# A change to a kernel

A Trainium2 kernel in raw Bass for eight cores. Each change is traced through the code before it is run; then its result is given, and at the end why.

## The inputs

From the reference program:

~~~python
D_MODEL = 1024
BATCH = 8
SEQ = 2048
DEPTH = 1
DEC_BATCH = 128
DEC_SEQ = 4
PAST_LEN = 16384
PAGE_SIZE = 128
D_CONV = D_MODEL
CONV_W = 31
D_POOL = D_MODEL
POOL_WINDOWS = (2, 4, 8, 16)
N_POOL_GROUPS = len(POOL_WINDOWS)
POOL_GROUP = D_POOL // N_POOL_GROUPS
MAX_POOL = max(POOL_WINDOWS)
D_FF = 4 * D_MODEL
N_MOD = 6
D_IN = 2 * D_CONV + D_POOL + 2 * D_MODEL
EPS = 1e-6
kernel_name = "conv_pool_gated_hybrid_step"
def setup_inputs(seed: int = 0) -> dict:
    key = jax.random.key(seed)
    ks = jax.random.split(key, 24)
    f32 = jnp.float32
    nrm = lambda k, shape, s: jax.random.normal(k, shape, f32) * s
    return {
        "x_prompt": nrm(ks[0], (BATCH, SEQ, D_MODEL), 1.0),
        "x_sample": nrm(ks[1], (DEC_BATCH, DEC_SEQ, D_MODEL), 1.0),
        "state_conv": nrm(ks[2], (DEPTH, DEC_BATCH, CONV_W - 1, D_CONV), 1.0),
        "state_pool": nrm(ks[3], (DEPTH, DEC_BATCH, MAX_POOL - 1, D_POOL), 1.0),
        "c_prompt": nrm(ks[4], (BATCH, D_MODEL), 1.0),
        "c_sample": nrm(ks[5], (DEC_BATCH, D_MODEL), 1.0),
        "w_ada": nrm(ks[6], (DEPTH, D_MODEL, N_MOD * D_MODEL), 0.5 * D_MODEL ** -0.5),
        "b_ada": nrm(ks[7], (DEPTH, N_MOD * D_MODEL), 0.01),
        "w_in": nrm(ks[8], (DEPTH, D_MODEL, D_IN), D_MODEL ** -0.5),
        "conv_w": nrm(ks[9], (DEPTH, CONV_W, D_CONV), CONV_W ** -0.5),
        "conv_b": nrm(ks[10], (DEPTH, D_CONV), 0.01),
        "ln_g": 1.0 + nrm(ks[11], (DEPTH, D_CONV), 0.05),
        "ln_b": nrm(ks[12], (DEPTH, D_CONV), 0.01),
        "w_conv_out": nrm(ks[13], (DEPTH, D_CONV, D_MODEL), D_CONV ** -0.5),
        "pool_mix": nrm(ks[14], (DEPTH, N_POOL_GROUPS, POOL_GROUP, POOL_GROUP), POOL_GROUP ** -0.5),
        "pool_scale": 1.0 + nrm(ks[15], (DEPTH, D_POOL), 0.05),
        "w_pool_out": nrm(ks[16], (DEPTH, D_POOL, D_MODEL), D_POOL ** -0.5),
        "w_out": nrm(ks[17], (DEPTH, D_MODEL, D_MODEL), D_MODEL ** -0.5),
        "w_ff1": nrm(ks[18], (DEPTH, D_MODEL, D_FF), D_MODEL ** -0.5),
        "w_ff2": nrm(ks[19], (DEPTH, D_FF, D_MODEL), D_FF ** -0.5),
        "final_g": 1.0 + nrm(ks[20], (D_MODEL,), 0.05),
    }
~~~

## The kernel

This version passes the check below. Parts that the changes do not touch are left out, as marked.

~~~python
import itertools
import numpy as np
from contextlib import ExitStack
import concourse.bass as bass
import concourse.mybir as mybir
from concourse.bass_utils import run_bass_kernel_spmd
F32 = mybir.dt.float32
BF16 = mybir.dt.bfloat16
AF = mybir.ActivationFunctionType
ALU = mybir.AluOpType
D = 1024
NCH = 8
SEQ = 2048
NT = 512
NTILES = SEQ // NT
NS = 16
LS = 4
NW = NS * LS
HC = 30
HP = 15
# ... lines 21 to 26 left out
SH1, SC1, G1, SH2, SC2, G2 = range(6)
CONV_B, LN_G, LN_B, FG = range(4)
# ... lines 29 to 37 left out
class Buf:
    __slots__ = ("name", "last_w", "readers")
    def __init__(self, name):
        self.name = name
        self.last_w = None
        self.readers = []
class Ins:
    __slots__ = ("eng", "fn", "deps", "sig", "cnt", "dma_key", "dma_val", "is_dma", "idx")
class Sched:
# ... lines 47 to 51 left out
    def op(self, eng, fn, reads=(), writes=(), dma_key=None, out_dma=False):
        ins = Ins()
        ins.eng = eng
        ins.fn = fn
        ins.sig = False
        ins.cnt = 0
        ins.is_dma = dma_key is not None
        ins.dma_key = dma_key
        ins.dma_val = 0
        ins.idx = len(self.q[eng])
        if ins.is_dma:
            v = self.dma_cnt.get(dma_key, 0) + 16
            self.dma_cnt[dma_key] = v
            ins.dma_val = v
        deps = {}
        for b in reads:
            if b.last_w is not None:
                deps[id(b.last_w)] = (b.last_w, True)
        for b in writes:
            if b.last_w is not None and id(b.last_w) not in deps:
                deps[id(b.last_w)] = (b.last_w, False)
            for r in b.readers:
                if id(r) not in deps:
                    deps[id(r)] = (r, False)
        final = []
        for d, raw in deps.values():
            if (not d.is_dma) and (not ins.is_dma) and d.eng == eng:
                if eng == "pe":
                    continue
                if not STRICT_SAME_ENGINE:
                    if not raw or ins.idx - d.idx >= SAFE_DIST:
                        continue
            final.append(d)
        ins.deps = final
        for b in reads:
            b.readers.append(ins)
        for b in writes:
            b.last_w = ins
            b.readers = []
        self.q[eng].append(ins)
        if out_dma:
            self.all_dma_out.append(ins)
        return ins
    def emit(self, stack):
# ... lines 96 to 114 left out
        for e in ENGS:
            n = (nsig[e] + EPOCH - 1) // EPOCH
            esems[e] = [stack.enter_context(nc.semaphore(f"s_{e}_{i}")) for i in range(max(n, 1))]
        dsems = {}
        for k in self.dma_cnt:
            dsems[k] = stack.enter_context(nc.semaphore("d_" + "_".join(str(x) for x in k)))
# ... lines 121 to 153 left out
def build_nc():
# ... lines 155 to 163 left out
    sconv = din("sconv", [NS, HC, D])
    spool = din("spool", [NS, HP, D])
# ... lines 166 to 176 left out
    ncs_old = dout("ncs_old", [NS, HC - LS, D])
    nps_old = dout("nps_old", [NS, HP - LS, D])
    ncs_new = dout("ncs_new", [128, NCH * NW])
    nps_new = dout("nps_new", [128, NCH * NW])
    with ExitStack() as st:
        S = Sched(nc)
        def sb(name, shape, dt=F32):
            return st.enter_context(nc.sbuf_tensor(name, list(shape), dt))
        def bufs(name, n):
            return [Buf(f"{name}{i}") for i in range(n)]
# ... lines 187 to 191 left out
        AW = HC + NT
        aext = sb("aext", [128, NCH, AW], BF16); aB = bufs("a", NCH)
        cf = sb("cf", [128, NCH, NT]); cfB = bufs("cf", NCH)
        pooled = sb("pooled", [128, NCH, NT], BF16); plB = bufs("pl", NCH)
        r2f = sb("r2f", [128, 32 * 512 + 256], BF16)
        sg32 = r2f[:].bitcast(F32)
        UW = NT + HP
        cuts = sorted({256 * i for i in range(33)} | {4096 + UW * i for i in range(9)} | {32 * 256 + 128})
        cutB = [(cuts[i], cuts[i + 1], Buf(f"sg{i}")) for i in range(len(cuts) - 1)]
        def segs(lo, hi):
            return [b for a, z, b in cutB if a < hi and z > lo]
        sgB = [segs(512 * i, 512 * (i + 1)) for i in range(17)]
        r2B = [segs(256 * i, 256 * (i + 1)) for i in range(32)]
        s_t = sb("s_t", [128, NCH, NT], BF16); sB = bufs("s", NCH)
        RINGS = {"q": (4, NT), "p": (4, NT + 16), "n": (3, NT)}
        tmps = {r: [(sb(f"t{r}{i}", [128, w]), Buf(f"t{r}{i}")) for i in range(n)] for r, (n, w) in RINGS.items()}
        accN = sb("accN", [128, NT]); accNB = Buf("accN")
        acc1 = sb("acc1", [128, NT]); acc1B = Buf("acc1")
# ... lines 210 to 216 stand in the diff
        scT = sb("scT", [128, NCH, NS + 1], BF16); scB = Buf("scT")
        cw = sb("cw_sb", [128, NCH, CW]); cwB = Buf("cw")
        vecs = sb("vecs", [128, 4, NCH]); vecB = Buf("vecs")
        psc = sb("psc_sb", [128, NCH]); pscB = Buf("psc")
        bT = sb("bT_sb", [128, 48]); bTB = Buf("bT")
        ident = sb("ident", [128, 128]); identB = Buf("ident")
        identb = sb("identb", [128, 128], BF16); identbB = Buf("identb")
        ones = sb("ones", [128, 128]); onesB = Buf("ones")
        oned = sb("oned", [128, 128]); onedB = Buf("oned")
        epst = sb("epst", [128, 1]); epsB = Buf("eps")
        invc = sb("invc", [128, 4, 16]); invB = Buf("invc")
        utail = sb("utail", [128, NCH, HP]); utB = bufs("ut", NCH)
        NSTAT = 6
        stat = [sb(f"stat{i}", [128, 4, 4]) for i in range(NSTAT)]; statB = bufs("stat", NSTAT)
        xs = sb("xs", [128, NCH, NW]); xsB = Buf("xs")
        hs = sb("hs", [128, NCH, NW], BF16); hsB = Buf("hs")
        cfs = sb("cfs", [128, NCH, NW]); cfsB = Buf("cfs")
        pls = sb("pls", [128, NCH, NW], BF16); plsB = Buf("pls")
# ... lines 235 to 255 left out
        def conv_banks(join):
            for i in CVB:
                assert i not in held and (i in lru) != join
                if join:
                    lru.append(i)
                else:
                    lru.remove(i)
        def get_ps(hold=False):
            i = next(b for b in lru if b not in held)
            lru.remove(i)
            lru.append(i)
            if hold:
                held.add(i)
            return psum[i], psB[i]
        def unhold(psb):
            i = psB.index(psb)
            held.discard(i)
            lru.remove(i)
            lru.append(i)
        def get_tmp(r):
            i = rr[r]; rr[r] = (i + 1) % RINGS[r][0]
            return tmps[r][i]
        def get_stat():
            i = rr["stat"]; rr["stat"] = (i + 1) % NSTAT
            return stat[i], statB[i]
        dg_live = set()
# ... lines 282 to 350 left out
        def mm(ps, pB, c0, c1, pairs):
            n = len(pairs)
            for i, (l, lB, r, rB) in enumerate(pairs):
                S.op("pe", lambda e, l=l, r=r, i=i: e.matmul(ps[:, c0:c1], lhsT=l, rhs=r, start=(i == 0), stop=(i == n - 1)),
                     reads=lB + rB, writes=[pB])
        def wcol(slot, k, c, ncols=512):
            return slot[:, k * ncols + c * 128:k * ncols + (c + 1) * 128]
# ... lines 358 to 365 left out
        for hf in range(2):
# ... lines 367 to 411 left out
        def sq_add(state, ap, b):
            if state["n"] == 0:
                state["n"] = 1
                state["first"] = (accN[:, :], accNB)
                S.op("act", lambda e: e.activation(out=accN[:, :], in_=ap, func=AF.Square), reads=[b], writes=[accNB])
                return
            t_, tB_ = get_tmp("q")
            S.op("act", lambda e: e.activation(out=t_[:, 0:NT], in_=ap, func=AF.Square), reads=[b], writes=[tB_])
            acc_add(state, accN, accNB, t_[:, 0:NT], tB_)
        def new_state():
            return {"n": 0, "first": None}
        def make_diag(rst, rB, np_=128, nq=4):
            d, dB = get_dgb()
            S.op("dve", lambda e: e.tensor_tensor(
                out=d[0:np_, 0:nq, 0:np_], in0=ident[0:np_, 0:np_].unsqueeze(1).to_broadcast([np_, nq, np_]),
                in1=rst.unsqueeze(2).to_broadcast([np_, nq, np_]), op=ALU.mult),
                reads=[identB, rB], writes=[dB])
            return d, dB
        def mean_bc(acc, aBuf):
            ps, pB = get_ps(hold=True)
            S.op("pe", lambda e: e.matmul(ps[:, 0:NT], lhsT=oned[:, :], rhs=acc[:, :], start=True, stop=True),
# ... lines 433 to 441 stand in the diff
            return ps, pB
        def mod_half(v, b):
            slot, slB, _ = use_block(("ada", ADA0 + 2 * v + b))
            ps, pB = get_ps()
            for cc in range(4):
                mm(ps, pB, cc * 17, (cc + 1) * 17, [(wcol(slot, k, cc), [slB], scT[:, k, :], [scB]) for k in range(NCH)])
            c0 = v * 8 + b * 4
            S.op("dve", lambda e: e.tensor_tensor(
                out=modT[:, c0:c0 + 4, :], in0=ps[:, 0:68].rearrange("p (c n) -> p c n", n=17),
                in1=bT[:, c0:c0 + 4].unsqueeze(2).to_broadcast([128, 4, 17]), op=ALU.add),
                reads=[pB, bTB], writes=[modB[v]])
            if v == G1:
                S.op("dve", lambda e: e.tensor_scalar(out=modT[:, c0:c0 + 4, :], in0=modT[:, c0:c0 + 4, :],
                                                      scalar1=0.5, scalar2=None, op0=ALU.mult), reads=[modB[v]], writes=[modB[v]])
            if v in (SC1, SC2):
                S.op("dve", lambda e: e.tensor_scalar(out=modT[:, c0:c0 + 4, :], in0=modT[:, c0:c0 + 4, :],
                                                      scalar1=1.0, scalar2=None, op0=ALU.add), reads=[modB[v]], writes=[modB[v]])
        def mcol(v, c):
            return modT[:, v * 8 + c, 0:1]
# ... lines 461 to 466 left out
        def s_rms():
# ... lines 468 to 475 left out
            st_, stB = get_stat()
# ... lines 477 to 486 left out
        def s_norm(dst, dstB, vsc, vsh):
            d, dB = yield from s_rms()
# ... lines 489 to 496 left out
        def s_pool():
# ... lines 498 to 520 left out
        def s_ln():
# ... lines 522 to 531 left out
            st_, stB = ln_small(ps, pB, NW, 1, 1)
# ... lines 533 to 540 left out
            S.op("dve", lambda e: e.tensor_tensor(out=cfs[:], in0=cfs[:], in1=vecs[:, LN_G, :].unsqueeze(2).to_broadcast([128, NCH, NW]),
                                                  op=ALU.mult), reads=[cfsB, vecB], writes=[cfsB])
            S.op("dve", lambda e: e.tensor_tensor(out=cfs[:], in0=cfs[:], in1=vecs[:, LN_B, :].unsqueeze(2).to_broadcast([128, NCH, NW]),
                                                  op=ALU.add), reads=[cfsB, vecB], writes=[cfsB])
            S.op("act", lambda e: e.activation(out=ss[:], in_=cfs[:], func=AF.Silu), reads=[cfsB], writes=[ssB])
        def s_resid(ps, pB, v):
            t_, tB_ = get_tmp("n")
            tv = t_[:, 0:NT].rearrange("p (c n) -> p c n", n=NW)
            S.op("dve", lambda e: e.tensor_tensor(out=v4(tv), in0=v4(psv(ps)), in1=mseq(v), op=ALU.mult), reads=[pB, modB[v]], writes=[tB_])
            S.op("dve", lambda e: e.tensor_tensor(out=xs[:], in0=xs[:], in1=tv, op=ALU.add), reads=[xsB, tB_], writes=[xsB])
        def load_x(t):
            for hf in range(2):
                S.op("sp", lambda e, hf=hf: e.dma_start(out=xT[t % 2][:, hf * 2048:(hf + 1) * 2048],
                                                        in_=xin[t][:, hf * 2048:(hf + 1) * 2048]),
                     writes=xTB[t % 2][4 * hf:4 * hf + 4] + (aesB if t == 1 else []), dma_key=("x", t % 2, hf))
        def norm1(t):
            b = t % 2
            sn = new_state()
            for j in range(NCH):
# ... lines 560 to 566 stand in the diff
                S.op("dve", lambda e, j=j, t_=t_: e.tensor_tensor(out=t_[:, 0:NT], in0=xch(b, j), in1=ps[:, 0:NT], op=ALU.mult),
                     reads=[xTB[b][j], pB], writes=[tB_])
                S.op("act", lambda e, j=j, t_=t_: e.activation(out=h[:, j, :], in_=t_[:, 0:NT], func=AF.Identity,
                                                               bias=mcol(SH1, j), scale=mcol(SC1, j)),
                     reads=[tB_, modB[SH1], modB[SC1]], writes=[hB[j]])
                if j in (1, 3, 5):
                    yield
# ... lines 574 to 580 stand in the diff
                S.op("dve", lambda e, j=j, t_=t_: e.tensor_tensor(out=t_[:, 0:NT], in0=xch(b, j), in1=ps[:, 0:NT], op=ALU.mult),
                     reads=[xTB[b][j], pB], writes=[tB_])
# ... lines 583 to 589 stand in the diff
            b = t % 2
            S.op("sp", lambda e: e.dma_start(out=yo[t][:, j0 * NT:j1 * NT], in_=xT[b][:, j0 * NT:j1 * NT]),
# ... lines 592 to 598 stand in the diff
                    S.op("dve", lambda e, j=j: e.scalar_tensor_tensor(out=xch(b, j), in0=xch(b, j), scalar=vecs[:, FG, j:j + 1],
                                                                      in1=ps[:, 0:NT], op0=ALU.mult, op1=ALU.mult),
                         reads=[xTB[b][j], vecB, pB], writes=[xTB[b][j]])
                    y_out(t, j, j + 1)
                unhold(pB)
                return
            for j in range(NCH):
                S.op("dve", lambda e, j=j: e.scalar_tensor_tensor(out=xch(b, j), in0=xch(b, j), scalar=vecs[:, FG, j:j + 1],
                                                                  in1=ps[:, 0:NT], op0=ALU.mult, op1=ALU.mult),
                     reads=[xTB[b][j], vecB, pB], writes=[xTB[b][j]])
                if j % 2 == 1:
                    y_out(t, j - 1, j + 1)
                    if j < 7:
                        yield
            unhold(pB)
        dgroups = []
        for t_ in range(NTILES):
# ... lines 616 to 636 left out
        def conv_taps_pe(t, j, ps, pB, ntap, sample=None):
# ... lines 638 to 652 left out
        def conv_evict(j, ps, pB, s1, s2):
            S.op("act", lambda e: e.activation(out=cf[:, j, :], in_=ps[:, 0:NT], func=AF.Identity,
                                               bias=vecs[:, CONV_B, j:j + 1], scale=1.0),
# ... lines 656 to 708 left out
        def ln_small(ps, pB, np_, nq, o2):
            st_, stB = get_stat()
# ... lines 711 to 713 left out
            S.op("act", lambda e: e.activation(out=st_[0:np_, 1, 0:nq], in_=st_[0:np_, 0, 0:nq], func=AF.Sqrt, bias=epst[0:np_, 0:1], scale=1.0),
                 reads=[stB, epsB], writes=[stB])
            S.op("dve", lambda e: e.reciprocal(out=st_[0:np_, 2, 0:nq], in_=st_[0:np_, 1, 0:nq]), reads=[stB], writes=[stB])
            S.op("dve", lambda e: e.scalar_tensor_tensor(out=st_[0:np_, 3, 0:nq], in0=ps[0:np_, 0:nq], scalar=-1.0, in1=st_[0:np_, 2, 0:nq],
                                                         op0=ALU.mult, op1=ALU.mult), reads=[pB, stB], writes=[stB])
            return st_, stB
        def ln(t):
            p1, p1B = mean_bc(acc1, acc1B)
            p2, p2B = mean_bc(acc2, acc2B)
            q_, qB_ = get_tmp("q")
            S.op("act", lambda e: e.activation(out=q_[:, 0:NT], in_=p1[:, 0:NT], func=AF.Square), reads=[p1B], writes=[qB_])
            S.op("dve", lambda e: e.tensor_tensor(out=p2[:, 0:NT], in0=p2[:, 0:NT], in1=q_[:, 0:NT], op=ALU.subtract),
                 reads=[p2B, qB_], writes=[p2B])
            yield
            rstd(p2, p2B, bcs[:], bcsB)
            unhold(p2B)
            yield
            for j in range(NCH):
# ... lines 732 to 738 stand in the diff
                     reads=[tB_, vecB], writes=[sB[j]] + (uxsB if t == 0 else []))
                if j < NCH - 1:
                    yield
            unhold(p1B)
        conv_state = {}
        def stage_A(t, hook):
            smp = t == 0
            bg["a"] = 0
            last = t == NTILES - 1
            for b in range(4):
                slot, slB, _ = use_block(("w", B_A + b))
                if smp:
                    sp_, spB = get_ps(hold=True)
                for jj in range(2):
                    j = 2 * b + jj
                    pg, pgB = get_ps()
                    mm(pg, pgB, 0, NT, [(wcol(slot, k, 2 * jj + 1), [slB], h[:, k, :], [hB[k]]) for k in range(NCH)])
# ... lines 756 to 770 left out
                    if smp and jj == 1:
                        unhold(spB)
                        j0 = 2 * b
                        t_, tB_ = get_tmp("n")
                        S.op("act", lambda e, sp_=sp_, t_=t_: e.activation(out=t_[:, 0:128], in_=sp_[:, 128:256], func=AF.Sigmoid),
                             reads=[spB], writes=[tB_])
                        S.op("dve", lambda e, sp_=sp_, t_=t_, j0=j0: e.tensor_tensor(
                            out=a32[:, j0 * NW:(j0 + 2) * NW], in0=sp_[:, 0:128], in1=t_[:, 0:128], op=ALU.mult),
                            reads=[spB, tB_], writes=[a32B])
                        S.op("dve", lambda e, j0=j0: e.tensor_copy(
                            out=aes[:, j0:j0 + 2, :, HC:HC + LS], in_=a32[:, j0 * NW:(j0 + 2) * NW].rearrange("p (c n t) -> p c n t", c=2, t=LS)),
                            reads=[a32B], writes=[aesB[b]])
                    bg["a"] = j + 1
                    if j == 1 and not smp:
                        bg["gen"] = conv_gen(t, new_state(), new_state())
                        bg["rate"] = 0.5
                        bg["credit"] = 0.0
                    if j >= 1:
# ... lines 789 to 794 stand in the diff
        def ue_bufs(i):
            return segs(4096 + i * UW, 4096 + (i + 1) * UW)
        PFIN = {3: 0, 6: 1, 8: 2, 10: 3, 12: 4, 13: 5, 14: 6, 15: 7}
        def pool_chain(j, g, w, ue, ueB, first):
            prev, pvB = ue, ueB
            d = 1
            two = []
            while d < w:
                lo = 2 * d - 1
                if len(two) < 2:
                    two.append(get_tmp("p"))
                nx, nxB = two[0] if (d in (1, 4)) else two[1]
                S.op("pool", lambda e, prev=prev, nx=nx, lo=lo, d=d: e.tensor_tensor(
                    out=nx[:, lo:UW], in0=prev[:, lo:UW], in1=prev[:, lo - d:UW - d], op=ALU.add), reads=pvB, writes=[nxB])
                prev, pvB = nx, [nxB]
                d *= 2
            yield
# ... lines 812 to 829 left out
        def stage_U(t, hook):
            chains = []
# ... lines 832 to 837 left out
            for i, j in enumerate(UORD):
                if i % 4 == 0:
                    slot, slB, _ = use_block(("w", B_U + i // 4))
# ... lines 841 to 874 left out
        def stage_G(t, gi, hook, chains=None):
            smp = t == 0
            bg["rate"] = 0.8
            base = B_GA if gi == 0 else B_GB
            if smp:
                sp_, spB = get_ps(hold=True)
            for j in range(NCH):
                if j % 4 == 0:
                    slot, slB, _ = use_block(("w", base + j // 4))
                pq, pqB = get_ps()
                mm(pq, pqB, 0, NT, [(wcol(slot, k, j % 4), [slB], h[:, k, :], [hB[k]]) for k in range(NCH)])
                ci = gi * 8 + j
                S.op("act", lambda e, ci=ci, pq=pq: e.activation(out=sg32[:, ci * 512:(ci + 1) * 512], in_=pq[:, 0:NT], func=AF.Tanh, scale=0.5),
                     reads=[pqB], writes=sgB[ci])
                if smp:
                    mm(sp_, spB, j * NW, (j + 1) * NW, [(wcol(slot, k, j % 4), [slB], hs[:, k, :], [hsB]) for k in range(NCH)])
                if chains is not None:
                    pool_turn(chains, 8 + j)
                pump(1.73)
                hook(j)
            if smp:
                unhold(spB)
                S.op("act", lambda e: e.activation(out=sgs[:, gi, :], in_=sp_[:, 0:512], func=AF.Tanh, scale=0.5), reads=[spB], writes=[sgsB[gi]])
# ... lines 898 to 919 left out
        def stage_PO(t, hook):
            smp = t == 0
            if smp:
                sp_, spB = get_ps(hold=True)
            for j in range(NCH):
                if j % 4 == 0:
                    if smp:
                        slot, slL, bmerged = merged[j // 4]
                    else:
                        slot, slB, _ = use_block(("w", B_PO + j // 4))
                        slL = [slB]
                pb_, pbB = get_ps()
                mm(pb_, pbB, 0, NT, [(wcol(slot, k, j % 4), slL, pooled[:, k, :], [plB[k]]) for k in range(NCH)])
                sgb = sg32[:, (8 + j) * 512:(9 + j) * 512]
                S.op("dve", lambda e, pb_=pb_, sgb=sgb: e.scalar_tensor_tensor(out=sgb, in0=sgb, scalar=1.0, in1=pb_[:, 0:NT], op0=ALU.add, op1=ALU.mult),
                     reads=[pbB] + sgB[8 + j], writes=sgB[8 + j])
                if smp:
                    mm(sp_, spB, j * NW, (j + 1) * NW, [(wcol(slot, k, j % 4), slL, pls[:, k, :], [plsB]) for k in range(NCH)])
                    if j % 4 == 3:
                        release(bmerged)
                hook(j)
            if smp:
                unhold(spB)
                S.op("dve", lambda e: e.scalar_tensor_tensor(out=sgs[:, 1, :], in0=sgs[:, 1, :], scalar=1.0, in1=sp_[:, 0:512], op0=ALU.add, op1=ALU.mult),
                     reads=[spB, sgsB[1]], writes=[sgsB[1]])
        def stage_CO(t, hook):
            smp = t == 0
            if smp:
                sp_, spB = get_ps(hold=True)
            for j in range(NCH):
                if j % 4 == 0:
                    slot, slB, _ = use_block(("w", B_CO + j // 4))
                pa_, paB = get_ps()
                mm(pa_, paB, 0, NT, [(wcol(slot, k, j % 4), [slB], s_t[:, k, :], [sB[k]]) for k in range(NCH)])
                sga = sg32[:, j * 512:(j + 1) * 512]
                S.op("dve", lambda e, pa_=pa_, sga=sga: e.scalar_tensor_tensor(out=sga, in0=sga, scalar=1.0, in1=pa_[:, 0:NT], op0=ALU.add, op1=ALU.mult),
                     reads=[paB] + sgB[j], writes=sgB[j])
                S.op("pool" if j < 6 else "dve", lambda e, j=j, sga=sga: e.tensor_tensor(out=pooled[:, j, :], in0=sga, in1=sg32[:, (8 + j) * 512:(9 + j) * 512],
                                                                    op=ALU.add), reads=sgB[j] + sgB[8 + j], writes=[plB[j]])
                if smp:
                    mm(sp_, spB, j * NW, (j + 1) * NW, [(wcol(slot, k, j % 4), [slB], ss[:, k, :], [ssB]) for k in range(NCH)])
                hook(j)
            if smp:
                unhold(spB)
                S.op("dve", lambda e: e.scalar_tensor_tensor(out=sgs[:, 0, :], in0=sgs[:, 0, :], scalar=1.0, in1=sp_[:, 0:512], op0=ALU.add, op1=ALU.mult),
                     reads=[spB, sgsB[0]], writes=[sgsB[0]])
                S.op("dve", lambda e: e.tensor_tensor(out=pls[:].rearrange("p c n -> p (c n)"), in0=sgs[:, 0, :], in1=sgs[:, 1, :], op=ALU.add),
                     reads=sgsB, writes=[plsB])
        def stage_O(t, hook):
# ... lines 969 to 973 left out
            for j in range(NCH):
                if j % 4 == 0:
                    slot, slB, _ = use_block(("w", B_O + j // 4))
# ... lines 977 to 988 left out
        def stage_F(t, smp):
            b = t % 2
            bg["rate"] = 0.97
            for jb in range(8):
                slot, slB, _ = use_block(("w", B_F1 + jb))
                if smp and jb % 2 == 0:
                    sp_, spB = get_ps(hold=True)
                for jj in range(4):
                    j = jb * 4 + jj
                    pf, pfB = get_ps()
# ... lines 999 to 1018 left out
            for j in range(NCH):
                slot, slB, _ = use_block(("w", B_F2 + j))
                pw, pwB = get_ps()
                for q in range(4):
                    for k in range(q * 8, q * 8 + 8):
                        S.op("pe", lambda e, k=k, pw=pw, slot=slot: e.matmul(
                            pw[:, 0:NT], lhsT=slot[:, k * 128:(k + 1) * 128], rhs=r2f[:, k * 512:(k + 1) * 512], start=(k == 0), stop=(k == 31)),
                            reads=[slB] + r2B[k], writes=[pwB])
                    pump(1.73)
                S.op("dve", lambda e, j=j, pw=pw: e.scalar_tensor_tensor(out=xch(b, j), in0=pw[:, 0:NT], scalar=mcol(G2, j), in1=xch(b, j),
                                                                         op0=ALU.mult, op1=ALU.add),
                     reads=[pwB, modB[G2], xTB[b][j]], writes=[xTB[b][j]])
                sq_add(sn, xch(b, j), xTB[b][j])
                if smp:
                    mm(sp_, spB, j * NW, (j + 1) * NW,
                       [(slot[:, k * 128:(k + 1) * 128], [slB], r2s[:, k * NW:(k + 1) * NW], [r2sB[k // 8]]) for k in range(32)])
            if smp:
                unhold(spB)
                s_resid(sp_, spB, G2)
        def last_end(t):
            b = t % 2
# ... lines 1040 to 1046 stand in the diff
                return xT[b][:, j * NT + c0:j * NT + c1]
            def sq(first, j, c0, c1, rB, wB):
                if first:
                    S.op("act", lambda e: e.activation(out=accN[:, c0:c1], in_=xv(j, c0, c1), func=AF.Square), reads=rB, writes=wB)
                    return
                t_, tB_ = get_tmp("q")
                S.op("act", lambda e: e.activation(out=t_[:, 0:c1 - c0], in_=xv(j, c0, c1), func=AF.Square), reads=rB, writes=[tB_])
                S.op("pool", lambda e: e.tensor_tensor(out=accN[:, c0:c1], in0=accN[:, c0:c1], in1=t_[:, 0:c1 - c0], op=ALU.add),
                     reads=[tB_] + wB, writes=wB)
            def resid(j, ps, pB, v, c0, c1, rB, wB):
# ... lines 1057 to 1123 stand in the diff
                c0 = hf * H
                for j in range(NCH):
                    slot, slB, _ = o_blk[j // 4]
                    ps, pB = get_ps()
                    mm(ps, pB, 0, H, [(wcol(slot, k, j % 4), [slB], pooled[:, k, c0:c0 + H], [plB[k]]) for k in range(NCH)])
                    resid(j, ps, pB, G1, c0, c0 + H, [xTB[b][j]], [xB[hf][j]])
                    if j < NCH - 1:
# ... lines 1131 to 1156 stand in the diff
                slot, slB, _ = use_block(("w", B_F1 + jb))
                for jj in range(4):
                    j = jb * 4 + jj
                    f1_group(slot, slB, j, 0, NT, [[sB[k], sHB[k]] for k in range(NCH)], r2B[j] + [rHB[j]])
            def f2_group(slot, slB, c0, c1, rd, hook):
                pw, pwB = get_ps()
                n = c1 - c0
                for k in range(32):
                    S.op("pe", lambda e, k=k: e.matmul(pw[:, 0:n], lhsT=slot[:, k * 128:(k + 1) * 128], rhs=r2f[:, k * 512 + c0:k * 512 + c1],
                                                       start=(k == 0), stop=(k == 31)), reads=[slB] + rd(k), writes=[pwB])
                    hook(k)
                return pw, pwB
            both = lambda k: r2B[k] + [rHB[k]]
            for j in range(6):
                slot, slB, _ = use_block(("w", B_F2 + j))
                pw, pwB = f2_group(slot, slB, 0, NT, both, nohook)
# ... lines 1173 to 1192 left out
        def s_final():
            d, dB = yield from s_rms()
# ... lines 1195 to 1201 left out
        def hooks(*acts):
            table = {}
            for j, fn in acts:
                table.setdefault(j, []).append(fn)
            def hook(j):
                for fn in table.get(j, ()):
                    fn()
            return hook
        def step(g):
            return lambda: next(g, None)
# ... lines 1212 to 1252 left out
        def late_loads():
            load_sh(2)
            load_sh(3)
            S.op("sp", lambda e: e.dma_start(out=uxs[:, 0:UTOT], in_=uhist), reads=[aB[3]], writes=sB + uxsB, dma_key=("c", 7))
        def pm_scale():
            for g in range(4):
                for eh in range(2):
                    S.op("act", lambda e, g=g, eh=eh: e.activation(
                        out=pmS[:, g, eh, :], in_=pmF[:, (g * 2 + eh) * 256:(g * 2 + eh + 1) * 256], func=AF.Copy,
                        scale=psc[:, 2 * g + eh:2 * g + eh + 1]), reads=plB + [pscB], writes=pmSB)
        def cv(*js):
            def go():
                for j in js:
                    conv0(j)
            return go
        def md(v, b):
            return lambda: mod_half(v, b)
        stage_A(0, hooks((3, late_loads), (3, cv(0)), (5, md(G1, 0)), (5, cv(1, 2)), (7, md(G1, 1)), (7, pm_scale), (7, cv(3))))
# ... lines 1271 to 1290 stand in the diff
            stage_A(t, hooks(*acts))
            stage_F(t - 1, t == 1)
            n3 = norm3(t - 1)
            acts = []
            if t == 1:
# ... lines 1296 to 1313 stand in the diff
                stage_O(t, hooks((1, step(n1)), (3, step(n1)), (5, step(n1))))
        assert blk["n"] == len(plan), (blk["n"], len(plan))
        S.emit(st)
    return nc
_NC_CACHE = {}
def kernel(x_prompt, x_sample, state_conv, state_pool, c_prompt, c_sample, w_ada, b_ada, w_in,
           conv_w, conv_b, ln_g, ln_b, w_conv_out, pool_mix, pool_scale, w_pool_out, w_out,
# ... lines 1321 to 1398 left out
~~~

## The check

Each version is built for the chip and then run in the instruction-level simulator with its race detector on. The run must end, and the outputs must be finite and agree with the reference within bounds. A version can fail by a data race, a semaphore race, a deadlock, NaN or inf, wrong values, a read of memory that it has not written, or a refusal by the build. The simulator fills memory that was never written with NaN and refuses most reads of bytes that still belong to an earlier tile. The race detector takes semaphore waits and drains, with what follows from them, as order. Queue order serves between TensorE's matmuls and transposes, except in the row-tile case below; on another engine it does not order a compute instruction's write after an earlier compute instruction's read, whatever the distance. It also counts as data races, when nothing orders them, two engines on one PSUM bank and 32-partition quadrant, reads included; two matmuls from different row tiles of one tiling mode into one bank and quadrant; and two Pool instructions in which different Q7 cores both read or both write the same 16 partitions, the cores being counted from each operand's start partition. A wait on an engine's compute instruction covers its earlier compute instructions. Most reads of SBUF or PSUM bytes last written under another tensor's name are refused, padding included.

## Change 1, to the kernel above

~~~diff
--- before.py
+++ after.py
@@ -210,7 +210,7 @@
         acc2 = sb("acc2", [128, NT]); acc2B = Buf("acc2")
         bcs = sb("bcs", [128, NT]); bcsB = Buf("bcs")
         NDGB = 2
-        dgb = [sb(f"dgb{i}", [128, 1, 128]) for i in range(NDGB)]; dgbB = bufs("dgb", NDGB)
+        dgb = [sb(f"dgb{i}", [128, 2, 128]) for i in range(NDGB)]; dgbB = bufs("dgb", NDGB)
         NDG = 2
         dgp = [sb(f"dgp{i}", [128, T_PE, 128], BF16) for i in range(NDG)]; dgpB = [bufs(f"dgp{i}_", T_PE) for i in range(NDG)]
         modT = sb("modT", [128, 48, NS + 1]); modB = bufs("mod", 6)
@@ -433,9 +433,9 @@
                  reads=[onedB, aBuf], writes=[pB])
             return ps, pB
         def rstd(ps, pB, out, oB):
-            S.op("act", lambda e: e.activation(out=ps[:, 0:NT], in_=ps[:, 0:NT], func=AF.Sqrt, bias=epst[:, 0:1], scale=1.0),
+            S.op("act", lambda e: e.activation(out=ps[:, 0:NT], in_=ps[:, 0:NT], func=AF.Ln, bias=epst[:, 0:1], scale=1.0),
                  reads=[pB, epsB], writes=[pB])
-            S.op("dve", lambda e: e.reciprocal(out=out, in_=ps[:, 0:NT]), reads=[pB], writes=[oB])
+            S.op("act", lambda e: e.activation(out=out, in_=ps[:, 0:NT], func=AF.Exp, scale=-0.5), reads=[pB], writes=[oB])
         def rms_bc():
             ps, pB = mean_bc(accN, accNB)
             rstd(ps, pB, ps[:, 0:NT], pB)
@@ -560,7 +560,9 @@
                 sq_add(sn, xch(b, j), xTB[b][j])
                 if j % 2 == 1:
                     yield
-            ps, pB = rms_bc()
+            ps, pB = mean_bc(accN, accNB)
+            yield
+            rstd(ps, pB, ps[:, 0:NT], pB)
             yield
             for j in range(NCH):
                 t_, tB_ = get_tmp("n")
@@ -574,7 +576,9 @@
             unhold(pB)
         def norm2(t):
             b = t % 2
-            ps, pB = rms_bc()
+            ps, pB = mean_bc(accN, accNB)
+            yield
+            rstd(ps, pB, ps[:, 0:NT], pB)
             yield
             for j in range(NCH):
                 t_, tB_ = get_tmp("n")
@@ -583,7 +587,7 @@
                 S.op("act", lambda e, j=j, t_=t_: e.activation(out=s_t[:, j, :], in_=t_[:, 0:NT], func=AF.Identity,
                                                                bias=mcol(SH2, j), scale=mcol(SC2, j)),
                      reads=[tB_, modB[SH2], modB[SC2]], writes=[sB[j]])
-                if j in (1, 3, 5):
+                if j == 3:
                     yield
             unhold(pB)
         def y_out(t, j0, j1):
@@ -592,7 +596,9 @@
                  reads=xTB[b][j0:j1], dma_key=("y", b, j0), out_dma=True)
         def norm3(t):
             b = t % 2
-            ps, pB = rms_bc()
+            ps, pB = mean_bc(accN, accNB)
+            yield
+            rstd(ps, pB, ps[:, 0:NT], pB)
             yield
             if t == NTILES - 1:
                 for j in range(NCH):
@@ -732,7 +738,7 @@
                 t_, tB_ = get_tmp("n")
                 S.op("dve", lambda e, j=j, t_=t_: e.tensor_tensor(out=t_[:, 0:NT], in0=cf[:, j, :], in1=p1[:, 0:NT], op=ALU.subtract),
                      reads=[cfB[j], p1B], writes=[tB_])
-                S.op("dve" if t > 0 and j % 2 else "pool", lambda e, t_=t_: e.tensor_tensor(out=t_[:, 0:NT], in0=t_[:, 0:NT], in1=bcs[:], op=ALU.mult),
+                S.op("pool", lambda e, t_=t_: e.tensor_tensor(out=t_[:, 0:NT], in0=t_[:, 0:NT], in1=bcs[:], op=ALU.mult),
                      reads=[tB_, bcsB], writes=[tB_])
                 S.op("act", lambda e, j=j, t_=t_: e.activation(out=s_t[:, j, :], in_=t_[:, 0:NT], func=AF.Silu,
                                                                bias=vecs[:, LN_B, j:j + 1], scale=vecs[:, LN_G, j:j + 1]),
@@ -789,6 +795,8 @@
                         pump(3.46)
                     hook(j)
             if last:
+                S.op("sp", lambda e: e.dma_start(out=ncs_old, in_=sconv[:, LS:HC, :]), dma_key=("o", 5), out_dma=True)
+                S.op("sp", lambda e: e.dma_start(out=nps_old, in_=spool[:, LS:HP, :]), dma_key=("o", 6), out_dma=True)
                 S.op("sp", lambda e: e.dma_start(out=ncpo, in_=a32[:, 0:NCH * HC]), reads=[a32B], dma_key=("o", 0), out_dma=True)
             if smp:
                 S.op("sp", lambda e: e.dma_start(out=ncs_new, in_=a32[:, :]), reads=[a32B], dma_key=("o", 1), out_dma=True)
@@ -1040,7 +1048,6 @@
             H = NT // 2
             xHB, sHB, rHB = bufs("xh", NCH), bufs("sh", NCH), bufs("rh", 32)
             accH = (accNB, Buf("accNh"))
-            rsH = (bcsB, Buf("bcsh"))
             xB = (xTB[b], xHB)
             s_B = (sB, sHB)
             def xv(j, c0, c1):
@@ -1057,67 +1064,62 @@
                 S.op("dve", lambda e: e.scalar_tensor_tensor(out=xv(j, c0, c1), in0=ps[:, 0:c1 - c0], scalar=mcol(v, j), in1=xv(j, c0, c1),
                                                              op0=ALU.mult, op1=ALU.add), reads=[pB, modB[v]] + rB, writes=wB)
             xtra = [None, None]
-            def stats(hf):
-                ps, pB = get_ps(True)
-                c0 = hf * H
-                t_, tB_ = xtra[hf]
-                S.op("pe", lambda e: e.matmul(ps[:, 0:H], lhsT=oned[:, :], rhs=accN[:, c0:c0 + H], start=True, stop=False),
-                     reads=[onedB, accH[hf]], writes=[pB])
-                S.op("pe", lambda e: e.matmul(ps[:, 0:H], lhsT=oned[:, :], rhs=t_[:, 0:H], start=False, stop=True),
-                     reads=[onedB, tB_], writes=[pB])
-                S.op("act", lambda e: e.activation(out=ps[:, 0:H], in_=ps[:, 0:H], func=AF.Sqrt, bias=epst[:, 0:1], scale=1.0),
-                     reads=[pB, epsB], writes=[pB])
-                S.op("dve", lambda e: e.reciprocal(out=bcs[:, c0:c0 + H], in_=ps[:, 0:H]), reads=[pB], writes=[rsH[hf]])
-                unhold(pB)
             def sq_last(j, hf):
                 c0 = hf * H
                 t_, tB_ = get_tmp("q")
                 S.op("act", lambda e: e.activation(out=t_[:, 0:H], in_=xv(j, c0, c0 + H), func=AF.Square), reads=[xB[hf][j]], writes=[tB_])
                 xtra[hf] = (t_, tB_)
             def n2(hf):
-                stats(hf)
+                ps, pB = get_ps(True)
+                c0 = hf * H
+                x_, xB_ = xtra[hf]
+                S.op("pe", lambda e: e.matmul(ps[:, 0:H], lhsT=oned[:, :], rhs=accN[:, c0:c0 + H], start=True, stop=False),
+                     reads=[onedB, accH[hf]], writes=[pB])
+                S.op("pe", lambda e: e.matmul(ps[:, 0:H], lhsT=oned[:, :], rhs=x_[:, 0:H], start=False, stop=True),
+                     reads=[onedB, xB_], writes=[pB])
+                S.op("act", lambda e: e.activation(out=ps[:, 0:H], in_=ps[:, 0:H], func=AF.Ln, bias=epst[:, 0:1], scale=1.0),
+                     reads=[pB, epsB], writes=[pB])
+                S.op("act", lambda e: e.activation(out=ps[:, 0:H], in_=ps[:, 0:H], func=AF.Exp, scale=-0.5), reads=[pB], writes=[pB])
                 yield
-                c0 = hf * H
                 for j in range(NCH):
-                    if j == 4:
-                        yield
                     t_, tB_ = get_tmp("n")
-                    S.op("dve", lambda e, j=j, t_=t_: e.tensor_tensor(out=t_[:, 0:H], in0=xv(j, c0, c0 + H), in1=bcs[:, c0:c0 + H], op=ALU.mult),
-                         reads=[xB[hf][j], rsH[hf]], writes=[tB_])
-                    if j % 3 == 2:
-                        S.op("pool", lambda e, j=j, t_=t_: e.tensor_scalar(out=s_t[:, j, c0:c0 + H], in0=t_[:, 0:H], scalar1=mcol(SC2, j),
-                                                                           scalar2=mcol(SH2, j), op0=ALU.mult, op1=ALU.add),
-                             reads=[tB_, modB[SH2], modB[SC2]], writes=[s_B[hf][j]])
-                        continue
+                    S.op("dve", lambda e, j=j, t_=t_: e.tensor_tensor(out=t_[:, 0:H], in0=xv(j, c0, c0 + H), in1=ps[:, 0:H], op=ALU.mult),
+                         reads=[xB[hf][j], pB], writes=[tB_])
                     S.op("act", lambda e, j=j, t_=t_: e.activation(out=s_t[:, j, c0:c0 + H], in_=t_[:, 0:H], func=AF.Identity,
                                                                    bias=mcol(SH2, j), scale=mcol(SC2, j)),
                          reads=[tB_, modB[SH2], modB[SC2]], writes=[s_B[hf][j]])
-            ON_POOL = (1, 4, 6)
+                    if j in (1, 3, 5):
+                        yield
+                unhold(pB)
             def n3(hf):
-                stats(hf)
+                ps, pB = get_ps()
+                c0 = hf * H
+                x_, xB_ = xtra[hf]
+                for q in range(2):
+                    S.op("pe", lambda e, q=q: e.matmul(ps[:, q:q + 1], lhsT=accN[:, c0 + q * 128:c0 + (q + 1) * 128], rhs=oned[:, 0:1],
+                                                       start=True, stop=False), reads=[accH[hf], onedB], writes=[pB])
+                    S.op("pe", lambda e, q=q: e.matmul(ps[:, q:q + 1], lhsT=x_[:, q * 128:(q + 1) * 128], rhs=oned[:, 0:1],
+                                                       start=False, stop=True), reads=[xB_, onedB], writes=[pB])
+                st_, stB = get_stat()
+                S.op("act", lambda e: e.activation(out=st_[:, 0, 0:2], in_=ps[:, 0:2], func=AF.Sqrt, bias=epst[:, 0:1], scale=1.0),
+                     reads=[pB, epsB], writes=[stB])
+                S.op("dve", lambda e: e.reciprocal(out=st_[:, 1, 0:2], in_=st_[:, 0, 0:2]), reads=[stB], writes=[stB])
+                d, dB = make_diag(st_[:, 1, 0:2], stB, 128, 2)
                 yield
-                c0 = hf * H
-                pre = {}
-                if hf == 1:
-                    for j in ON_POOL:
-                        t_, tB_ = get_tmp("n")
-                        pre[j] = (t_, tB_)
-                        S.op("act", lambda e, j=j, t_=t_: e.activation(out=t_[:, 0:H], in_=xv(j, c0, c0 + H), func=AF.Copy, scale=vecs[:, FG, j:j + 1]),
-                             reads=[xB[hf][j], vecB], writes=[tB_])
+                dg_live.discard(dgbB.index(dB))
+                pb, pbB = get_ps(True)
+                S.op("pe", lambda e: e.matmul(pb[:, 0:H], lhsT=ones[:, :], rhs=d[:, 0:2, :].rearrange("p q n -> p (q n)"), start=True, stop=True),
+                     reads=[onesB, dB], writes=[pbB])
                 for j in range(NCH):
-                    if j in pre:
-                        t_, tB_ = pre[j]
-                        S.op("pool", lambda e, j=j, t_=t_: e.tensor_tensor(out=xv(j, c0, c0 + H), in0=t_[:, 0:H], in1=bcs[:, c0:c0 + H], op=ALU.mult),
-                             reads=[tB_, rsH[hf]], writes=[xB[hf][j]])
-                    else:
-                        S.op("dve", lambda e, j=j: e.scalar_tensor_tensor(out=xv(j, c0, c0 + H), in0=xv(j, c0, c0 + H), scalar=vecs[:, FG, j:j + 1],
-                                                                          in1=bcs[:, c0:c0 + H], op0=ALU.mult, op1=ALU.mult),
-                             reads=[xB[hf][j], vecB, rsH[hf]], writes=[xB[hf][j]])
+                    S.op("dve", lambda e, j=j: e.scalar_tensor_tensor(out=xv(j, c0, c0 + H), in0=xv(j, c0, c0 + H), scalar=vecs[:, FG, j:j + 1],
+                                                                      in1=pb[:, 0:H], op0=ALU.mult, op1=ALU.mult),
+                         reads=[xB[hf][j], vecB, pbB], writes=[xB[hf][j]])
                     if j % 2 == 1:
                         S.op("sp", lambda e, j=j: e.dma_start(
                             out=yo[t].rearrange("p (c n) -> p c n", n=NT)[:, j - 1:j + 1, c0:c0 + H],
                             in_=xT[b][:].rearrange("p (c n) -> p c n", n=NT)[:, j - 1:j + 1, c0:c0 + H]),
                             reads=xB[hf][j - 1:j + 1], dma_key=("yh", hf, j), out_dma=True)
+                unhold(pbB)
             o_blk = [use_block(("w", B_O + i), keep=True) for i in range(2)]
             na, nb = n2(0), n2(1)
             for hf in range(2):
@@ -1131,26 +1133,38 @@
                         sq(j == 0, j, c0, c0 + H, [xB[hf][j]], [accH[hf]])
                     else:
                         sq_last(j, hf)
-                    if hf == 1 and j in (2, 6):
+                    if hf == 1 and j in (1, 6):
                         next(na)
             for i in range(2):
                 release(o_blk[i][2])
-            next(na, None)
+            for _ in na:
+                pass
             f_blk = [use_block(("w", B_F1 + i), keep=True) for i in range(2)]
+            def f1_evict(pf, pfB, j, c0, c1, wr):
+                n = c1 - c0
+                S.op("act", lambda e: e.activation(out=pf[:, 0:n], in_=pf[:, 0:n], func=AF.Relu), reads=[pfB], writes=[pfB])
+                S.op("act", lambda e: e.activation(out=r2f[:, j * 512 + c0:j * 512 + c1], in_=pf[:, 0:n], func=AF.Square), reads=[pfB], writes=wr)
             def f1_group(slot, slB, j, c0, c1, rd, wr):
                 pf, pfB = get_ps()
-                n = c1 - c0
-                mm(pf, pfB, 0, n, [(wcol(slot, k, j % 4), [slB], s_t[:, k, c0:c1], rd[k]) for k in range(NCH)])
-                S.op("act", lambda e: e.activation(out=pf[:, 0:n], in_=pf[:, 0:n], func=AF.Relu), reads=[pfB], writes=[pfB])
-                S.op("act", lambda e: e.activation(out=r2f[:, j * 512 + c0:j * 512 + c1], in_=pf[:, 0:n], func=AF.Square), reads=[pfB], writes=wr)
+                mm(pf, pfB, 0, c1 - c0, [(wcol(slot, k, j % 4), [slB], s_t[:, k, c0:c1], rd[k]) for k in range(NCH)])
+                f1_evict(pf, pfB, j, c0, c1, wr)
             for hf in range(2):
-                for i in range(2):
-                    for jj in range(4):
-                        j = i * 4 + jj
-                        f1_group(f_blk[i][0], f_blk[i][1], j, hf * H, (hf + 1) * H, [[s_B[hf][k]] for k in range(NCH)],
-                                 r2B[j] if hf == 0 else [rHB[j]])
-                        if hf == 0 and j in (0, 3, 5):
-                            next(nb, None)
+                c0, c1 = hf * H, (hf + 1) * H
+                six = [get_ps() for _ in range(5)]
+                for k in range(NCH):
+                    for j, (pf, pfB) in enumerate(six):
+                        slot, slB, _ = f_blk[j // 4]
+                        S.op("pe", lambda e, k=k, j=j, pf=pf, slot=slot: e.matmul(
+                            pf[:, 0:H], lhsT=wcol(slot, k, j % 4), rhs=s_t[:, k, c0:c1], start=(k == 0), stop=(k == NCH - 1)),
+                            reads=[slB, s_B[hf][k]], writes=[pfB])
+                    if hf == 0 and k == 2:
+                        next(nb)
+                for j, (pf, pfB) in enumerate(six):
+                    f1_evict(pf, pfB, j, c0, c1, r2B[j] if hf == 0 else [rHB[j]])
+                    if hf == 0:
+                        next(nb, None)
+                for j in range(5, 8):
+                    f1_group(f_blk[1][0], f_blk[1][1], j, c0, c1, [[s_B[hf][k]] for k in range(NCH)], r2B[j] if hf == 0 else [rHB[j]])
             for i in range(2):
                 release(f_blk[i][2])
             for jb in range(2, 8):
@@ -1271,20 +1285,18 @@
         chains = stage_U(0, hooks((3, md(SC2, 0)), (3, cv(4)), (7, md(SC2, 1)), (7, cv(5))))
         lns, lnp = s_ln(), ln(0)
         mg0, mg1 = merge_po(0), merge_po(1)
-        S.op("sp", lambda e: e.dma_start(out=ncs_old, in_=sconv[:, LS:HC, :]), dma_key=("o", 5), out_dma=True)
-        S.op("sp", lambda e: e.dma_start(out=nps_old, in_=spool[:, LS:HP, :]), dma_key=("o", 6), out_dma=True)
         stage_G(0, 0, hooks((0, cv(6)), (3, md(SH2, 0)), (3, cv(7)), (7, md(SH2, 1))), chains)
-        stage_G(0, 1, hooks((0, step(lns)), (2, s_pool), (2, step(lns)), (3, lambda: conv_banks(True)), (3, step(lnp)), *[(j, step(mg0)) for j in (3, 4, 5, 6)],
-                            (5, step(lnp)), (6, step(lnp)), (7, step(lnp)), (7, step(mg1))))
+        stage_G(0, 1, hooks((1, step(lns)), (2, s_pool), (3, step(lns)), (4, lambda: conv_banks(True)), (4, step(lnp)), *[(j, step(mg0)) for j in (2, 3, 4, 5)],
+                            (5, step(lnp)), (6, step(lnp)), (7, step(lnp)), (6, step(mg1)), (7, step(mg1))))
         load_x(1)
         n1 = norm1(1)
-        stage_PO(0, hooks(*[(j, step(mg1)) for j in range(3)], *[(j, step(lnp)) for j in range(6)], *[(j, step(n1)) for j in (1, 3, 5, 7)]))
-        stage_CO(0, hooks((3, step(n1)), (7, step(n1))))
+        stage_PO(0, hooks(*[(j, step(mg1)) for j in range(2)], *[(j, step(lnp)) for j in range(6)], *[(j, step(n1)) for j in (1, 3, 5, 7)]))
+        stage_CO(0, hooks((3, step(n1)), (4, step(n1)), (7, step(n1))))
         stage_O(0, hooks((1, step(n1)), (3, step(n1)), (5, step(n1))))
         for t in range(1, NTILES):
+            conv_banks(False)
             n2 = norm2(t - 1)
-            conv_banks(False)
-            acts = [(0, step(n2))] + [(j, step(n2)) for j in ((2, 3, 4, 5) if t > 1 else (2, 2, 3, 4))]
+            acts = [(0, step(n2)), (1, step(n2)), (2, step(n2)), (3, step(n2))]
             if t == 1:
                 sn2 = s_norm(ss, ssB, SC2, SH2)
                 acts += [(0, step(sn2)), (3, step(sn2)), (5, step(sn2))]
@@ -1296,18 +1308,18 @@
                 sf = s_final()
                 acts += [(3, step(sf)), (4, step(sf)), (7, step(sf))]
             chains = stage_U(t, hooks(*acts))
-            stage_G(t, 0, hooks((6, step(n3))), chains)
+            stage_G(t, 0, hooks((5, step(n3)), (6, step(n3))), chains)
             drain()
             conv_banks(True)
             lnp = ln(t)
             last = t == NTILES - 1
             n1 = iter(()) if last else norm1(t + 1)
-            acts = [(0, step(n3)), (1, step(lnp)), (1, step(n3)), (2, step(lnp)), (2, step(n3)), (3, step(n3))] + [(j, step(lnp)) for j in (4, 5, 6, 7)]
+            acts = [(0, step(n3)), (1, step(lnp)), (2, step(lnp)), (1, step(n3)), (2, step(n3)), (3, step(n3))] + [(j, step(lnp)) for j in (4, 5, 6, 7)]
             if not last:
                 acts.append((4, lambda t=t: load_x(t + 1)))
             stage_G(t, 1, hooks(*acts))
             stage_PO(t, hooks(*[(j, step(lnp)) for j in range(4)], *[(j, step(n1)) for j in (1, 3, 5, 7)]))
-            stage_CO(t, hooks((4, step(n1)), (7, step(n1))))
+            stage_CO(t, hooks((4, step(n1)), (5, step(n1)), (7, step(n1))))
             if last:
                 last_end(t)
             else:
~~~

### Trace

1. The hunks, in order:
- `dgb` goes from [128,1,128] to [128,2,128] F32: 512 B more per slot, 1 KiB per partition in all.
- `rstd`: Sqrt plus DVE reciprocal become Act Ln and Act Exp with scale -0.5.
- `norm1`, `norm2`, `norm3`: `rms_bc` is split into `mean_bc`, a yield, then `rstd`. `norm2` keeps one yield in its j loop.
- `ln`: the `bcs` multiply is always on Pool.
- `stage_A`: the `ncs_old` and `nps_old` DMAs move under `if last`.
- `last_end`: `rsH` and `stats` go. `n2` keeps its scale in PSUM, and `n3` uses a diagonal matmul. F1 blocks 0-1 become five interleaved groups plus three single ones.
- Driver: hook positions of s_ln, merge, ln, n1, n2 and n3 move, and `conv_banks(False)` precedes `norm2(t-1)`.

2. `dgb`: is `nq=2` in bounds? `make_diag(st_[:, 1, 0:2], stB, 128, 2)` writes d[0:128,0:2,0:128], exactly the new tensor. `get_dgb` and the space total are left out; growth is 1 KiB.

3. `rstd`: exp(-0.5·ln(v+eps)) is 1/sqrt(v+eps). Both ops run on Act, which reads and writes PSUM in F32. Exp names `reads=[pB]`, so it depends on Ln. In `ln`, `oB` is `bcsB`, which Pool's multiply reads. This closes on `reads=[tB_, bcsB]`.

4. Generator trips. `norm1` needs four steps for squares, one for the mean, one for rstd, three for j=1,3,5 and one to end: 10. For t=0 the hooks give PO 4, CO 3, O 3 = 10; the loop also gives 4+3+3. `norm2` needs 4 and has hooks 0,1,2,3. `norm3` needs 6: G0 at 5 and 6, G1 at 0,1,2,3. `ln(0)` needs 10: 4 in G plus 6 in PO. Every generator ends, so each `unhold` is reached.

5. Could `accN` be overwritten before the split mean reads it? `norm1`'s mean is its fifth step, at CO j=3 or 4, before stage_O's squares. `norm2`'s mean is at stage_A j=0, before stage_F. `norm3`'s is at G0 j=5, before the next `norm1` squares in PO. All reads precede the rewrite, and the `accNB` entries order them.

6. `merge_po` now takes its second mg0 step at G1 hook 3, before block GB+1 is fetched at j=4; it came after before. Whether that step calls `use_block` is left out, so nothing is concluded. mg0 still has 4 steps and mg1 2+2.

7. The moved DMAs are DRAM to DRAM from inputs, with keys ("o",5) and ("o",6), each issued once at t=3. They have no reader inside the kernel. `ln`'s Pool multiply has both inputs in SBUF (`t_`, `bcs`), legal for Pool.

8. `n2` in `last_end`: the DVE multiply takes one PSUM input, `ps[:, 0:H]`, and one SBUF input. Steps are 1 for stats, then j=1, 3, 5, then the end. na gets two steps and is then exhausted by `for _ in na`. Its `xtra[0]` was set at hf=0, j=7; before its read only one "q" slot of four is taken. The hf=1 writes carry `sHB`, which has no earlier readers, but Act already waited on `sB`'s readers in the hf=0 trip, so the CO matmuls are covered.

9. `n3`: two [128,1] groups share one bank. q=0 finishes before q=1's start clears bits; the Trainium skill's PSUM page says `first_mm` clears bits and not data, so column 0 survives. The ones-matmul gives 2·128 = 256 = H columns. The final DVE op has one PSUM input, `pb`. It has one yield, as before. This closes.

10. Banks in F1: five `get_ps()` calls move five banks to the tail of `lru`, and `next(nb)` at k=2 takes a sixth and holds it. Two banks remain free; the three single groups then reuse banks through Buf tracking. No collision.

11. Which columns do the five groups read? The added line is
`S.op("pe", lambda e, k=k, j=j, pf=pf, slot=slot: e.matmul(pf[:, 0:H], lhsT=wcol(slot, k, j % 4), rhs=s_t[:, k, c0:c1], ...)`.
k, j, pf and slot are bound as defaults; c0 and c1 are not. `Sched.op` only stores `ins.fn = fn` and never calls it, so the body runs at `S.emit(st)`, after `last_end` has returned. c0 and c1 belong to `last_end` and were set by `c0, c1 = hf * H, (hf + 1) * H`; after hf=1 they are 256 and 512. Lines 1173 to 1192 are left out and might rebind them, but one pair would still serve both halves. On the printed lines, hf=0's 40 matmuls (k 0..7, j 0..4) read s_t[:, k, 256:512], while their declared dependency is `s_B[0][k]`, the first half. The old code was safe: `mm` was given an evaluated slice.

12. Is that stray read ordered against the second-half writer, `n2(1)`? That writer is Act with `writes=[s_B[1][j]]`, that is `sHB[j]`; no hf=0 matmul is recorded as a reader there. Only incidental order remains. PE order at the end is k=7 with j=0,1,2,3,4. Act order is: Relu of evict 0 (waits on matmul k=7, j=0), then s_t chunks 0,1; evict 1 (k=7, j=1), chunks 2,3; evict 2 (k=7, j=2), chunks 4,5; evict 3 (k=7, j=3), chunks 6,7; evict 4 (k=7, j=4).

13. Chunks 0 to 6 are read at k ≤ 6, all earlier on PE than any k=7 matmul, so evict waits cover them. Chunk 7 differs: the matmul k=7, j=4 reads s_t[:, 7, 256:512], and Act writes those bytes after waiting only for k=7, j=3. The wait on the j=4 matmul comes in evict 4, after the write. The DVE multiply before the write waits on `pB` (Exp) and `xHB[7]` and on the "n" ring's Act readers, none of them that matmul. Neither side waits for the other: a write and a read of the same SBUF bytes on two engines, unordered.

14. The values are wrong too. hf=0's first five FF chunks take second-half columns, mostly before `n2(1)` rewrites them, when `ln`'s output still stands there. That output was written, so this is no unwritten read. The hf=1 groups get the columns they meant to.

15. Ranking. The unordered PE read against the Act write of s_t chunk 7 does not depend on timing, and the detector meets it while the simulation runs. The wrong first-half outputs of tile 3 are certain too, but show only in the comparison at the end. Bank counts, generator trips and operand legality closed. The forecast is a data race on `s_t`, with wrong values behind it.

Verdict before the run: it fails with a data race (chance of passing: 4 in 100).

### Result

The version failed with a data race.

~~~text
RaceCondition: Single-core race (core 0)
WRITE(s_t) without proper synchronization with prior op READ(s_t) which is PE instruction #5883, but this WRITE is only synchronized with PE instructions through #5882.
Prior Instruction I-6903 :  PE Matmult out=[dt.float32@ps5_set:[[512, 128], [1, 256]]] in=[dt.bfloat16@s_t_set+3840:[[4096, 128], [1, 256]], dt.bfloat16@ring2_set+3584:[[4096, 128], [1, 128]]] start_tensor_calc=False stop_tensor_calc=True tile_size=(128, 128) tile_position=(0, 0)  update:S[s_pe_0]++1
Current Instruction I-9794 : ACT Activation out=[dt.bfloat16@s_t_set+3840:[[4096, 128], [1, 256]]] in=[dt.float32@tn1_set:[[512, 128], [1, 256]], dt.float32@modT_set+527:[[816, 128], [1, 1]], dt.float32@modT_set+663:[[816, 128], [1, 1]], 0] func=ActivationFunctionType.Identity  update:S[s_act_0]++1
~~~

## Trying a fix

Steps 11 to 13 found this fault. PE #5883 is the k=7, j=4 matmul of the hf=0 trip. Its in= shows s_t_set+3840, which is 7*512+256: chunk 7, second half, through late-bound c0. The Act write at +3840 is n2(1)'s, synchronized only through #5882, the j=3 matmul.

~~~diff
--- before.py
+++ after.py
@@ -1155,5 +1155,5 @@
                     for j, (pf, pfB) in enumerate(six):
                         slot, slB, _ = f_blk[j // 4]
-                        S.op("pe", lambda e, k=k, j=j, pf=pf, slot=slot: e.matmul(
+                        S.op("pe", lambda e, k=k, j=j, pf=pf, slot=slot, c0=c0, c1=c1: e.matmul(
                             pf[:, 0:H], lhsT=wcol(slot, k, j % 4), rhs=s_t[:, k, c0:c1], start=(k == 0), stop=(k == NCH - 1)),
                             reads=[slB, s_B[hf][k]], writes=[pfB])
~~~

With c0 and c1 bound as defaults, the hf=0 matmuls read columns 0 to 255, which s_B[0][k] declares, and n2(1) writes only columns 256 to 511. The eviction helper takes both as parameters, so its closures are already fixed. No instruction, bank or byte is added. What remains is a second fault that the race hid: the moved merge step, the left-out get_dgb and lines 1173 to 1192, or the accuracy of Ln and Exp. Chance of passing: 86 in 100.

The patched version passed the check.

The run confirms that binding `c0` and `c1` closes the reported race and that the outputs agree with the reference; the patched version was not run on a chip. The patch cures the fault: each hf=0 matmul reads the half that it declares. It adds no wait and gives up no part of the change, the interleaving included. None of the risks named in the forecast led to a failure; no hunk was tested alone.

## Why change 1 failed

A stored lambda reads its free names when it is called, so a slice formed inside it needs its bounds fixed when it is stored wherever those names are rebound before the call. Free names that are never rebound, such as `c0` in `n2`, are safe. This follows from the code: `Sched.op` keeps `ins.fn = fn`. Before the change, `f1_group` handed `mm` a slice already evaluated. A chip would be harmed: five F1 groups take wrong columns for the first half whatever the timing, which the code settles (not run).

The trace in hindsight. Steps 11 to 13 decided it, and they hold: late binding first, then the one chunk that no wait covers.

Step 6 rested on left-out lines and concluded nothing. Step 11 noted left-out lines that might rebind `c0`; the message's offset settles that doubt, since it shows the second half. The wrong values of step 14 were never reported, because the race ended the run first; the patched version's outputs agree with the reference.

To carry over. When a call that took an evaluated slice is inlined into a stored lambda inside a loop, check that every name used in the slice that is rebound before the call is fixed at storing, as a default or through a helper's parameter, and that the declared buffers match the bytes read when it is called.
